# A change to a kernel

A Trainium2 kernel in raw Bass. Each change is traced through the code before it is run; then its result is given, and at the end why.

## The inputs

From the reference program:

~~~python
D_MODEL = 1024
BATCH = 1
SEQ = 128
DEPTH = 2
DEC_BATCH = 1
DEC_SEQ = 256
PAST_LEN = 128
GRID_W = 64
N_EVEN = (DEPTH + 1) // 2
N_ODD = DEPTH // 2
N_MOD = 6
EPS = 1e-6
SSD_HEADDIM = 64
SSD_HEADS = D_MODEL // SSD_HEADDIM
D_SSD = SSD_HEADS * SSD_HEADDIM
SSD_GROUPS = 4
SSD_STATE = 128
SSD_CHUNK = 128
CONV_W = 5
CONV_CH = D_SSD + 2 * SSD_GROUPS * SSD_STATE
D_SGU = D_MODEL
SGU_GROUPS = 4
SGU_GDIM = D_SGU // SGU_GROUPS
SGU_CHUNK = 128
IN_COLS = D_SSD + CONV_CH + 2 * SSD_HEADS + 2 * D_SGU
MLA_HEADS = 8
Q_RANK = 384
KV_RANK = 256
QK_NOPE = 128
QK_ROPE = 64
V_HEAD = 128
QK_DIM = QK_NOPE + QK_ROPE
ROPE_AXIS = QK_ROPE // 2
ROPE_THETA = 10000.0
Q_BLOCK = 128
D_FF = 2816
N_EXPERTS = 8
TOP_K = 2
MOE_BLOCK = 128
kernel_name = 'hybrid_ssd_sgu_mla_dit_step'
~~~

The reference program's inputs, by name, type and shape:

~~~text
x_prompt: float32 [1, 128, 1024]
x_sample: float32 [1, 256, 1024]
c: float32 [1, 1024]
state_ssm: float32 [1, 1, 2, 16, 64, 128]
cache_ckv: float32 [1, 1, 128, 256]
cache_kpe: float32 [1, 1, 128, 64]
c_ctx: float32 [1024]
w_mod: float32 [2, 1024, 6144]
b_mod: float32 [2, 6144]
w_in: float32 [1, 1024, 5152]
conv_w: float32 [1, 5, 2048]
conv_b: float32 [1, 2048]
dt_bias: float32 [1, 2, 16]
a_log: float32 [1, 2, 16]
d_skip: float32 [1, 16]
ssd_norm: float32 [1, 1024]
sgu_norm: float32 [1, 1024]
w_sp: float32 [1, 4, 128, 128]
b_sp: float32 [1, 4, 128]
w_out: float32 [1, 2048, 1024]
ffn_w_gate: float32 [1, 1024, 2816]
ffn_w_up: float32 [1, 1024, 2816]
ffn_w_down: float32 [1, 2816, 1024]
w_dq: float32 [1, 1024, 384]
q_a_norm: float32 [1, 384]
w_uq: float32 [1, 384, 1536]
w_dkv: float32 [1, 1024, 320]
kv_a_norm: float32 [1, 256]
w_ukv: float32 [1, 256, 2048]
q_norm: float32 [1, 192]
k_norm: float32 [1, 192]
w_o: float32 [1, 1024, 1024]
router: float32 [1, 1024, 8]
moe_w_gate: float32 [1, 8, 1024, 2816]
moe_w_up: float32 [1, 8, 1024, 2816]
moe_w_down: float32 [1, 8, 2816, 1024]
~~~

## The kernel

This version passes the check below. Parts that the changes do not touch are left out, as marked.

~~~python
from contextlib import ExitStack
import numpy as np
import concourse.bass as bass
from concourse import mybir
F32 = mybir.dt.float32
I32 = mybir.dt.int32
U32 = mybir.dt.uint32
ACT = mybir.ActivationFunctionType
ALU = mybir.AluOpType
AXX = mybir.AxisListType.X
P = 128
D = 1024
KT = D // P
NT = 3
TOK = NT * P
# ... lines 16 to 19 left out
HPG = HEADS // GROUPS
# ... lines 21 to 27 left out
MH, QR, KVR, NOPE, ROPE, VH = 8, 384, 256, 128, 64, 128
# ... lines 29 to 37 left out
BANKS = 8
# ... lines 39 to 76 left out
def hybrid_trunk(nc, x_prompt, x_sample, c, state_ssm, cache_ckv, cache_kpe, c_ctx, w_mod, b_mod,
# ... lines 78 to 82 left out
    with ctx:
# ... lines 84 to 95 left out
        beyond, before = CST[:, 4 * P:5 * P], CST[:, 5 * P:6 * P]
# ... lines 97 to 162 left out
        (v4_a, kt_a, kp_a, qt_a, qp_a, kq_a, ckvT_a, ckv_a, kpe_a, qaT_a) = lay(
            [KTILES * D, MH * 512, 4 * 512, MH * TOK, 4 * TOK, 2 * MH * QK, 2 * 512, KTILES * KVR, KTILES * ROPE, 3 * TOK])
        VV = v4_a.rearrange("p (k n) -> p k n", k=KTILES)
        kTn = kt_a.rearrange("p (h t) -> p h t", h=MH)
        kTr = kp_a.rearrange("p (h t) -> p h t", h=4)
        qTn = qt_a.rearrange("p (h t) -> p h t", h=MH)
        qTr = qp_a.rearrange("p (h t) -> p h t", h=4)
        kq_v = kq_a.rearrange("p (b n) -> p b n", b=2)
        KQN = kq_v[:, :, 0:D].rearrange("p b (h n) -> p b h n", h=MH)
        KQR = kq_v[:, :, D:].rearrange("p b (h n) -> p b h n", h=MH)
# ... lines 173 to 178 left out
        junk = xn_a[:, 1152:1152 + MH * QK]
        rt = xn_a[:, 1152:1152 + 1024].rearrange("p (b h a m) -> p b h a m", b=4, h=MH, a=2)
        PR = kq_a[:, 0:4 * TOK].rearrange("p (b n) -> p b n", b=4)
        PT = [kq_a[:, 4 * TOK:4 * TOK + 896]] + [xn_a[:, 896 * n:896 * n + 896] for n in range(3)]
# ... lines 183 to 244 left out
        PSUM = [ctx.enter_context(nc.psum_tensor(f"bank{b}", [P, 512], F32)) for b in range(BANKS)]
# ... lines 246 to 249 left out
        bank_full = [sem(f"bank_full{b}") for b in range(BANKS)]
        bank_free = [sem(f"bank_free{b}") for b in range(BANKS)]
# ... lines 252 to 269 left out
        mx_ready, pr_ready = sems("mx_ready", "pr_ready")
# ... lines 271 to 278 left out
        MOD_GROUP = {"scan": [(0, j) for j in range(4, 10)],
                     "ffn": [(0, 10), (0, 11)] + [(1, j) for j in range(5)],
                     "mla": [(1, j) for j in range(5, 12)]}
# ... lines 282 to 294 left out
        def ff_chunks(label, wg, wu, wd):
            for j, (f0, n) in enumerate(GU):
                chunk((label, "gu", j), (0, kmaj(wg)[:, :, P * f0:P * (f0 + n)]),
                      (2048, kmaj(wu)[:, :, P * f0:P * (f0 + n)]))
                if label == "ffn" and j < 5:
# ... lines 300 to 319 left out
        ff_chunks("ffn", ffn_w_gate[0], ffn_w_up[0], ffn_w_down[0])
# ... lines 321 to 336 left out
        def part(label, k, n, at=0):
            return ring[:, where[label][0], at:at + k * n].rearrange("p (k n) -> p k n", k=k)
        def pair_chunks(j):
            return [("ffn", "gu", i) for i, (f0, _) in enumerate(GU) if f0 // 2 == j]
# ... lines 341 to 348 left out
        fills, place, turn = [0] * BANKS, {}, [0]
# ... lines 350 to 360 left out
        MOE_PLACE, MOE_PER = {}, [0] * BANKS
        for n, label in enumerate(MOE_FILLS):
            MOE_PER[(n + 6) % BANKS] += 1
            MOE_PLACE[label] = ((n + 6) % BANKS, MOE_PER[(n + 6) % BANKS])
        for label, b in ((("y", 0, 0), 2), (("y", 0, 1), 3), (("y", 1, 0), 0), (("y", 1, 1), 1), (("y", 2, 0), 4), (("y", 2, 1), 5),
                         (("T5", 0), 6), (("T5", 1), 7), (("X", 0, 0), 6), (("X", 0, 1), 7)):
            MOE_PER[b] += 1
            MOE_PLACE[label] = (b, MOE_PER[b])
        moe_base = [0] * BANKS
# ... lines 370 to 385 left out
        MOE_CHUNKS = ([(s, j, hk) for j in range(HC) for s in ("g", "u") for hk in range(2)]
                      + [("g", HC, 0), ("u", HC, 0)] + [("d", q, 0) for q in range(NDN)])
        PER = len(MOE_CHUNKS)
        def moe_landed(label, e):
            n = e * PER + MOE_CHUNKS.index(label)
            return mslot_full[n % MRING], 16 * (n // MRING + 1)
        def moe_part(label, e, k):
            return mslot[(e * PER + MOE_CHUNKS.index(label)) % MRING].rearrange("p (k n) -> p k n", k=k)
        TILES = [("k", 3), ("k", 0), ("k", 1), ("k", 2), ("q", 0), ("q", 1), ("q", 2)]
        HEAD_TILES = [(2 * hp + hh, t) for hp in range(MH // 2) for t in range(NT) for hh in range(2)]
        PAIRS_AHEAD = 2
        TURNS = [(t, g) for t in range(NT) for g in range(GROUPS)]
        w_release, sq_at, added = {}, {}, {}
        ROOTS = ([("n", 0), "v", ("y", 0), ("y", 1), ("y", 2), ("n", 1), ("n", 2), ("kq", 0), "ckv", "qa"]
                 + [("kq", i) for i in range(1, 7)] + [("n", 3)])
        def root_at(label):
            n = ROOTS.index(label)
            return n + 1, stat[:, 8 * n:8 * n + 8]
        const_dram = nc.inline_tensor(consts_np, name="tables").ap()
        x_rows = nc.dram_tensor("expert_rows", [ROWS, D], F32, kind="Internal").ap()
        y_rows = nc.dram_tensor("expert_out", [ROWS, D], F32, kind="Internal").ap()
        y_halves = y_rows.rearrange("r (h d) -> (r h) d", h=2)
        y_quarters = y_rows.rearrange("r (h d) -> (r h) d", h=4)
        block = ctx.enter_context(nc.Block())
        @block.tensor
        def _(pe):
            mm, tp = nc.tensor.matmul, nc.tensor.transpose
            def fill(label, bank=None):
                if bank is None and turn[0] % BANKS == held_bank[0]:
                    turn[0] += 1
                b = turn[0] % BANKS if bank is None else bank
                turn[0] += bank is None
                fills[b] += 1
                place[label] = (b, fills[b])
                if fills[b] > 1:
                    pe.wait_ge(bank_free[b], fills[b] - 1)
                return PSUM[b], bank_full[b]
            def landed(label):
                pe.wait_ge(ring_full[where[label][0]], where[label][1])
            held_bank = [None]
            used = [0]
            def used_amid(label, last):
                used[0] += 1
                last.then_inc(chunk_used, 1)
                released[label] = (chunk_used, used[0])
# ... lines 431 to 438 stand in the diff
                for k, src in enumerate(sources):
                    last = tp(bank[:, k * P:(k + 1) * P], src, ident)
                last.then_inc(full, 1)
            pe.wait_ge(const_loaded, 16)
            pe.wait_ge(banks_zero, 1)
            pe.wait_ge(prow_loaded, 16 * 8)
            bank, full = fill("col")
            tp(bank[:, 0:112], praw[0:112, 0, :], ident[0:112, 0:112])
            tp(bank[:, 112:223], praw[0:111, 1, :], ident[0:111, 0:111]).then_inc(full, 1)
            def to_feature_major(n, awake=0):
                for t in range(NT):
                    for half in range(2):
                        blocks(("nt", n, t, half), [XN[:, t, (4 * half + k) * P:(4 * half + k + 1) * P] for k in range(4)],
                               (xn_ready, NT * n + t + 1) if half == 0 else None, awake if t == 0 else 0)
            def ht_ready(n):
                for t in range(NT):
                    pe.wait_ge(*drained(("nt", n, t, 0)))
                    pe.wait_ge(*drained(("nt", n, t, 1)))
            def mod_rows(layer, j, at=None, n=0):
                label = ("mod", layer, j)
                bank, full = fill(("mr", layer, j), at)
                keep_awake(bank, n)
                landed(label)
                w = part(label, KT, 512)
                for k in range(KT):
                    q = 32 * (k % 4)
                    last = mm(bank[q:q + 2, :], sv[:, :, k], w[:, k, :], start=(k < 4), stop=(k >= 4))
                last.then_inc(full, 1)
                released[label] = filled(("mr", layer, j))
            def mod_columns(layer, j, at=None):
                pe.wait_ge(*drained(("mr", layer, j)))
                bank, full = fill(("mc", layer, j), at)
                side = MOD_ORDER.index(j) % 2
                for m in range(4):
                    last = mm(bank[:, 2 * m:2 * m + 2], mrow[:, side, m * P:(m + 1) * P], pick[:, 0:2], start=True, stop=True)
                last.then_inc(full, 1)
            def mod_grouped(name, layer, j):
                label, group = ("mod", layer, j), MOD_GROUP[name]
                n = group.index((layer, j))
                landed(label)
                w = part(label, KT, 512)
                if n == 0:
                    pe.wait_ge(svz_ready, 1)
                    bank, full = fill(("mr", name))
                    held_bank[0] = place["mr", name][0]
                bank = PSUM[held_bank[0]]
                for k in range(KT):
                    q = 32 * (k % 4)
                    last = mm(bank[q:q + 32, :], svz[:, k, 30 - 2 * n:62 - 2 * n], w[:, k, :],
                              start=(n == 0 and k < 4), stop=(n == len(group) - 1 and k >= 4))
                if n < len(group) - 1:
                    used_amid(label, last)
# ... lines 491 to 500 stand in the diff
                last.then_inc(full, 1)
            def gate_rows(layer, which, n, sides=(0, 1)):
                pe.wait_ge(mod_ready, MOD_READY[layer, which])
                for s in sides:
                    for half in range(2):
                        bank, full = fill(("gb", n, s, half))
                        for k in range(4):
                            m = which * KT + 4 * half + k
                            last = tp(bank[:, k * P:(k + 1) * P], modT[:, layer, m, s:s + 1].to_broadcast([P, P]), ident)
                        last.then_inc(full, 1)
            def token_major(name, label, lhs, kt, width):
                landed(label)
                w = part(label, kt, width)
                for t in range(NT):
                    bank, full = fill((name, t))
                    for k in range(kt):
                        last = mm(bank[:, 0:width], lhs[:, k, t * P:(t + 1) * P], w[:, k, :], start=(k == 0), stop=(k == kt - 1))
                    last.then_inc(full, 1)
                released[label] = filled((name, NT - 1))
            pe.wait_ge(sv_ready, 1)
            def first_rows(half):
                for t in range(NT):
                    pe.wait_ge(xn_ready, t + 1)
                    blocks(("nt", 0, t, half), [XN[:, t, (4 * half + k) * P:(4 * half + k + 1) * P] for k in range(4)])
            mod_rows(0, 0)
            mod_columns(0, 0)
            mod_rows(0, 2, n=7)
            first_rows(0)
            mod_columns(0, 2)
            begun = [fill(("xbc", m, "p")) for m in range(4)]
            spare = turn[0] % BANKS
            turn[0] += 1
            keep_awake(begun[0][0], 7)
            for t in range(NT):
                pe.wait_ge(*drained(("nt", 0, t, 0)))
            landed(("xbc", 0))
            w = part(("xbc", 0), KT, 512)
            def begin(m):
                for k in range(4):
                    mm(begun[m][0][:, 0:TOK], w[:, k, m * P:(m + 1) * P], HT[:, k, :], start=(k == 0), stop=False)
            begin(0)
            begin(1)
            mod_rows(0, 1, spare)
            begin(2)
            mod_columns(0, 1, spare)
# ... lines 546 to 549 left out
            for j in range(4):
# ... lines 551 to 557 left out
                for m in range(4):
                    bank, full = begun[m] if j == 0 else fill(("xbc", 4 * j + m, "p"))
# ... lines 560 to 563 left out
                if j == 0:
                    pe.wait_ge(wsp_loaded, 16)
                    blocks("wsp", [praw[:, 2 + g, :] for g in range(SGRP)])
                if j == 2:
                    pe.wait_ge(small_loaded, 16 * 15)
                    bank, full = fill("dt_lanes")
# ... lines 570 to 574 left out
            bank, full = fill("dt")
# ... lines 576 to 582 left out
            for t in range(NT):
                pe.wait_ge(vn_ready, t + 1)
                for half in range(2):
                    bank, full = fill(("sg", t, half))
# ... lines 587 to 591 left out
            for t in range(NT):
                for q in range(3):
                    blocks(("xs", t, q), [CV[:, 4 * q + k, TOK0[t]:TOK0[t] + P] for k in range(4)])
            pe.wait_ge(dta_ready, 1)
            bank, full = fill("cs")
# ... lines 597 to 602 left out
            for t in range(NT):
                bank, full = fill(("cb", t))
# ... lines 605 to 608 left out
            for d in range(2):
                for half in range(2):
                    blocks(("st", d, half), [st_raw[:, d, 4 * half + k, :] for k in range(4)])
            def z_tile(j, t):
# ... lines 613 to 615 left out
                bank, full = fill((("z", j, "p"), t))
# ... lines 617 to 622 left out
            for d in range(2):
                pe.wait_ge(xde_ready, d + 1)
                for half in range(2):
                    bank, full = fill(("cst", d, half))
# ... lines 627 to 630 left out
            def state_output(t, d):
                for half in range(2):
                    bank, full = fill(("off", t, d, half))
# ... lines 634 to 643 left out
            for d in range(2):
                pe.wait_ge(xde_ready, 3 + d)
                for half in range(2):
                    bank, full = fill(("own", d, half))
# ... lines 648 to 652 left out
            def decays(i):
                bank, full = fill(("sc", i))
# ... lines 655 to 665 left out
            for i, (t, g) in enumerate(TURNS):
                if i + 1 < len(TURNS):
                    decays(i + 1)
                if i in SCAN_MODS:
                    mod_grouped("scan", 0, SCAN_MODS[i])
                if g % 2 == 0:
                    bank, full = fill(("y", t, g // 2))
                pe.wait_ge(wm_ready, i + 1)
                for h in range(HPG):
                    hh = HPG * g + h
                    last = mm(bank[:, (hh % 8) * HD:(hh % 8 + 1) * HD], EW[:, i % 2, h * P:(h + 1) * P],
                              XS[:, t, hh * HD:(hh + 1) * HD], start=True, stop=True)
# ... lines 678 to 683 left out
            mod_group_columns("scan")
            for t in range(NT):
                for half in range(2):
                    blocks(("yu", t, half), [U[:, t, (4 * half + k) * P:(4 * half + k + 1) * P] for k in range(4)])
# ... lines 688 to 691 left out
            for t in range(2):
                for half in range(2):
                    pe.wait_ge(*drained(("yu", t, half)))
                bank, full = fill((("wout", 0, "p"), t))
# ... lines 696 to 698 left out
            for t in range(NT):
                pe.wait_ge(yn_ready, t + 1)
                for half in range(2):
                    blocks(("yy", t, half), [Y[:, t, (4 * half + k) * P:(4 * half + k + 1) * P] for k in range(4)])
# ... lines 703 to 712 left out
            bank, full = fill((("wout", 0, "p"), 2))
# ... lines 714 to 719 left out
            for j in (10, 11):
                mod_grouped("ffn", 0, j)
            to_feature_major(1)
            first_plain = fill(("plain", 0))
# ... lines 724 to 729 left out
            def plain_products(n):
                bank, full = first_plain if n == 0 else fill(("plain", n))
                half_product(bank, 0, quarter_w(n, 0, 0), quarter_x(0, 0), True, False)
                half_product(bank, HTOK, quarter_w(n, 0, 1), quarter_x(1, 0), False, True).then_inc(full, 1)
            def summed_products(n):
                sums = wsum[:, n % 3]
                bank, full = fill(("ends", n))
# ... lines 737 to 741 left out
                bank, full = fill(("mid", n))
                half_product(bank, 0, sums[:, 1], xsum[:, 1], True, True).then_inc(full, 1)
                bank, full = fill(("both", n))
                half_product(bank, 0, sums[:, 0], xsum[:, 0], True, False)
                half_product(bank, HTOK, sums[:, 2], xsum[:, 2], False, True).then_inc(full, 1)
            for j in range(PAIRS):
# ... lines 748 to 760 left out
                if j < 5:
                    mod_grouped("ffn", 1, j)
                if j == 7:
                    mod_group_columns("ffn")
# ... lines 765 to 767 left out
            for dp in range(4):
                banks = [fill(("down", dp, t)) for t in range(NT)]
                for fh in range(2):
                    label = ("ffn", "dn", dp, fh)
                    landed(label)
                    w = part(label, FH, 256)
                    for t in range(NT):
                        for f in range(FH):
                            last = mm(banks[t][0][:, 0:256], aT[:, FH * fh + f, t * P:(t + 1) * P], w[:, f, :],
                                      start=(fh == 0 and f == 0), stop=(fh == 1 and f == FH - 1))
                        if fh == 1:
                            last.then_inc(banks[t][1], 1)
                    if fh == 0:
                        used_amid(label, last)
                    else:
                        released[label] = filled(("down", dp, NT - 1))
            for j in (5, 6):
                mod_grouped("mla", 1, j)
            to_feature_major(2)
            pe.wait_ge(cache_loaded, 32)
            def turn_ckv(t):
                blocks(("ckvT", t), [ckv[:, t, k * P:(k + 1) * P] for k in range(2)])
            turn_ckv(3)
            mod_grouped("mla", 1, 7)
            def expand(i):
                kind, t = TILES[i]
                if kind == "k":
                    if i == 0:
                        landed("ukv")
                    pe.wait_ge(*drained(("ckvT", t)))
                    w = part("ukv", 2, 2048)
                    for j in range(4):
                        bank, full = fill(("kv", t, j))
                        for k in range(2):
                            last = mm(bank[:, :], ckvT[:, k, t * P:(t + 1) * P], w[:, k, 512 * j:512 * j + 512], start=(k == 0), stop=(k == 1))
                        last.then_inc(full, 1)
                    released["ukv"] = filled(("kv", t, 3))
                else:
                    pe.wait_ge(*drained(("qaT", t)))
                    for j in range(4):
                        if t == 0 and j % 2 == 0:
                            landed(("uq", j // 2))
                        w = part(("uq", j // 2), 3, 768)
                        bank, full = fill(("q", t, j))
                        for k in range(3):
                            last = mm(bank[:, 0:384], qaT[:, k, t * P:(t + 1) * P], w[:, k, 384 * (j % 2):384 * (j % 2) + 384], start=(k == 0), stop=(k == 2))
                        last.then_inc(full, 1)
                        released[("uq", j // 2)] = filled(("q", t, j))
            expand(0)
            ht_ready(2)
            token_major("dkv_p", "dkv", HT, KT, KVR + ROPE)
            token_major("dq_p", "dq", HT, KT, QR)
            for t in range(NT):
                pe.wait_ge(ckv_ready, t + 1)
                turn_ckv(t)
            for t in range(NT):
                blocks(("qaT", t), [qa[:, t, k * P:(k + 1) * P] for k in range(3)], (qa_ready, t + 1), 5 if t == 0 else 0)
            for i in range(len(TILES)):
# ... lines 826 to 832 stand in the diff
                    blocks(("hT", i, q), [KQN[:, i % 2, 4 * q + k, :] for k in range(4)],
                           (kq_ready, i + 1) if q == 0 else None, 4 if last_k else 0)
                blocks(("hT", i, 2), [kq_v[:, i % 2, D + k * P:D + (k + 1) * P] for k in range(4)])
# ... lines 836 to 845 stand in the diff
                    r = 64 * hh
                    mm(banks[hh][0][:, 0:kn], qTr[r:r + 64, h // 2, t * P:(t + 1) * P], kTr[r:r + 64, h // 2, k0:k0 + kn],
                       start=False, stop=True).then_inc(banks[hh][1], 1)
# ... lines 849 to 855 stand in the diff
                              start=(k == 0), stop=(k == 2))
# ... lines 857 to 870 stand in the diff
            for h in range(MH):
                pe.wait_ge(*drained(("o", h)))
            for j, (_, w_) in enumerate(WO_COLS):
                token_major(("wo", j, "p"), ("wo", j), OT, KT, w_)
            gate_rows(1, 5, 3, (0,))
            first_ahead = pe.mark_branch_hint_location()
            to_feature_major(3, 5)
            bank, full = fill("lg_lanes")
            keep_awake(bank, 3)
            ht_ready(3)
            for k in range(KT):
                q = 32 * (k % 4)
                last = mm(bank[q:q + 8, 0:TOK], wrt[:, k, :], HT[:, k, :], start=(k < 4), stop=(k >= 4))
            last.then_inc(full, 1)
            def rows_again(t):
                for half in range(2):
                    blocks(("h2", t, half), [HT[:, 4 * half + k, t * P:(t + 1) * P] for k in range(4)])
            rows_again(0)
            pe.wait_ge(*drained("lg_lanes"))
            bank, full = fill("lg")
            for t in range(NT):
                last = mm(bank[:, 8 * t:8 * t + 8], lg_lanes[:, t * P:(t + 1) * P], pick[:, 0:NE], start=True, stop=True)
            last.then_inc(full, 1)
            rows_again(1)
            bank, full = fill("rank")
            keep_awake(bank, 3)
            pe.wait_ge(sel_ready, 1)
            tiles = sel.rearrange("p t e -> p (t e)")
            mm(bank[:, 0:24], before, tiles, start=True, stop=False)
            mm(bank[:, 24:48], ones, tiles, start=False, stop=False)
            mm(bank[:, 8:24], ones, tiles[:, 0:16], start=False, stop=False)
            mm(bank[:, 16:24], ones, tiles[:, 0:8], start=False, stop=True).then_inc(full, 1)
            rows_again(2)
            for t in range(2):
                pe.wait_ge(*drained(("h2", t, 0)))
                pe.wait_ge(*drained(("h2", t, 1)))
            pe.wait_ge(ps_ready, 1)
            for q in range(2):
                bank, full = fill(("ga0", q))
                for t in range(NT):
                    if q == 0 and t == 2:
                        pe.wait_ge(*drained(("h2", 2, 0)))
                        pe.wait_ge(*drained(("h2", 2, 1)))
                    for k in range(4):
                        last = mm(bank[:, k * P:(k + 1) * P], H2[:, t, (4 * q + k) * P:(4 * q + k + 1) * P], PS[:, t, :],
                                  start=(t == 0 and k == 0), stop=(t == NT - 1 and k == 3))
                last.then_inc(full, 1)
            gate_rows(1, 5, 3, (1,))
            for b in range(BANKS):
# ... lines 920 to 1095 left out
            def output(e, pieces):
                banks = {}
                for q in range(NDN):
# ... lines 1099 to 1111 left out
                    for i in (range(len(pieces)) if q == 0 else reversed(range(len(pieces)))):
                        w = pieces[i][1]
                        if q == 0:
                            for h in range(halves(w)):
                                banks[i, h] = moe_fill(("y", i, h), e)
                        for f in (2 * q, 2 * q + 1):
                            if f % 4 == 0:
                                pe.wait_ge(*moe_drained(("T", f // 4, i) if f // 4 < HC else ("T5", i // 2), e))
                            if w == 96:
                                last = output_96(banks[i, 0], banks[i, 1], act_of(f, i, w), wt[:, f % 2, :], f)
                                continue
                            for h in range(2):
                                out = banks[i, h][0][0:w, :] if w > 64 else banks[i, 0][0][h * w:(h + 1) * w, :]
# ... lines 1125 to 1127 left out
                                if f == FT - 1 and w > 64:
                                    last.then_inc(banks[i, h][1], 1)
                            if f == FT - 1 and w == 64:
                                last.then_inc(banks[i, 0][1], 1)
# ... lines 1132 to 1202 left out
        def _(act):
# ... lines 1204 to 1224 left out
            def mod_row(layer, j):
                n = MOD_ORDER.index(j)
                if n >= 2:
                    act.wait_ge(*filled(("mc", layer, MOD_ORDER[n - 2])))
                evacuate(("mr", layer, j), [(mrow[:, n % 2, :], bank_of(("mr", layer, j))[:, :])])
            def mod_group(name, before_it):
                act.wait_ge(*filled(before_it))
                evacuate(("mr", name), [(mrow[:, 0, :], bank_of(("mr", name))[:, :])])
# ... lines 1233 to 1369 left out
            mod_group("scan", ("sc", len(TURNS) - 1))
# ... lines 1371 to 1389 left out
            for j in range(PAIRS):
# ... lines 1391 to 1399 left out
                if j == 5:
                    mod_group("ffn", ("mc", "scan"))
# ... lines 1402 to 1409 left out
            def expanded(i):
# ... lines 1411 to 1422 left out
                if kind == "k":
                    if t == 3:
                        act.wait_ge(cache_loaded, 32)
                    else:
                        act.wait_ge(ckv_ready, 3)
                    copy(KQR[:, i % 2, :, :], kpe[:, t, :].unsqueeze(1).broadcast_to([P, MH, ROPE])).then_inc(kpe_ready, 1)
                    act.wait_ge(kpe_ready, i + 1)
                for j in range(4):
                    act.wait_ge(*drained((kind if kind == "q" else "kv", t, j)))
                if i > 0:
                    act.wait_ge(kq_ready, i)
                squares[0] += 1
                sq_at[("kq", i)] = squares[0]
                act_fn(junk, kq_v[:, i % 2, :], ACT.Square).then_inc(sq_done, 1)
                root(("kq", i), MH)
            def turned(i):
                kind, t = TILES[i]
                n_to, r_to = (kTn, kTr) if kind == "k" else (qTn, qTr)
                gain = 0 if kind == "k" else 1
                act.wait_ge(*filled(("hT", i, 0)))
                act_fn(n_to[:, 0:4, t * P:(t + 1) * P], bank_of(("hT", i, 0))[:, :].rearrange("p (k t) -> p k t", k=4), ACT.Copy,
                       scale=gcol[:, gain:gain + 1]).then_inc(drained(("hT", i, 0))[0], 1)
                act.wait_ge(*filled(("hT", i, 2)))
                act_fn(r_to[:, :, t * P:(t + 1) * P], bank_of(("hT", i, 2))[:, :].rearrange("p (k t) -> p k t", k=4), ACT.Copy,
                       scale=1.0 if t in (1, 2) else gcol[:, 2 + gain:3 + gain]).then_inc(drained(("hT", i, 2))[0], 1)
            ckv_turned(3)
            expanded(0)
            for t in range(NT):
                evacuate(("dkv_p", t), [(ckv[:, t, :], bank_of(("dkv_p", t))[:, 0:KVR]), (kpe[:, t, :], bank_of(("dkv_p", t))[:, KVR:KVR + ROPE])])
            for t in range(NT):
                act.wait_ge(*drained(("dkv_p", t)))
                square_sum("ckv", t, ckv[:, t, :], kq_v[:, 1, 0:KVR])
            root("ckv", NT)
            for t in range(NT):
                evacuate(("dq_p", t), [(qa[:, t, :], bank_of(("dq_p", t))[:, 0:QR])])
            for t in range(NT):
                act.wait_ge(*drained(("dq_p", t)))
                square_sum("qa", t, qa[:, t, :], kq_v[:, 1, KVR:KVR + QR])
            root("qa", NT)
            for t in range(NT):
                ckv_turned(t)
            for t in range(NT):
                label = ("qaT", t)
                act.wait_ge(*filled(label))
                for k in range(3):
                    last = act_fn(qaT[:, k, t * P:(t + 1) * P], bank_of(label)[:, k * P:(k + 1) * P], ACT.Copy, scale=qanc[:, k:k + 1])
                last.then_inc(drained(label)[0], 1)
            act.wait_ge(sq_done, squares[0])
# ... lines 1471 to 1477 stand in the diff
                b = bank_of(("pT", n))
                if t == 0:
                    pair = (PT[h % 4][:, 0:P], b[:, 0:P])
                else:
                    pair = (PT[h % 4][:, P:896].rearrange("p (k q) -> p k q", k=3)[:, :, (t - 1) * P:t * P],
                            b[:, 0:TOK].rearrange("p (k q) -> p k q", k=3))
                evacuate(("pT", n), [pair])
            for n, (h, t) in enumerate(HEAD_TILES):
                kn = P if t == 0 else TOK
                act.wait_ge(mx_ready, n + 1)
                if n >= 4:
                    act.wait_ge(*filled(("pT", n - 4)))
                act_fn(PR[:, n % 4, 0:kn], bank_of(("s", n))[:, 0:kn], ACT.Exp, bias=nmx[:, n:n + 1], scale=QK ** -0.5,
# ... lines 1491 to 1496 stand in the diff
            norm_squares(3)
            root(("n", 3), NT)
            gates(3, (0,))
            modulated(3, 1, 3)
            evacuate("lg_lanes", [(lg_lanes, bank_of("lg_lanes")[:, 0:TOK])])
            for t in range(NT):
                evacuate(("h2", t, 0), [(H2[:, t, 0:512], bank_of(("h2", t, 0))[:, :])])
            evacuate(("ga0", 0), [(xe[:, 0, 0:4, :].rearrange("p k t -> p (k t)"), bank_of(("ga0", 0))[:, :])])
            gates(3, (1,))
            act.wait_ge(ex8_arg, 1)
            act_fn(gpair[:, 0:3], gpair[:, 0:3], ACT.Exp).then_inc(ex8_ready, 1)
            def moe_evacuate(label, e, out, in_):
                act.wait_ge(*moe_filled(label, e))
                copy(out, in_).then_inc(moe_drained(label, e)[0], 1)
            def rows_turned(i, e):
                moe_evacuate(("X", i, 0), e, xe[:, i, 0:4, :].rearrange("p k t -> p (k t)"), moe_bank_of(("X", i, 0))[:, :])
            def gated(j, i, e):
                act.wait_ge(*moe_filled(("g", j, i), e))
                act_fn(sgm[:, j % 2, i, :], moe_bank_of(("g", j, i))[:, :], ACT.Silu).then_inc(moe_drained(("g", j, i), e)[0], 1)
            for e in range(NE):
                gated(0, 0, e)
                for i in (1, 2):
                    rows_turned(i, e)
                for i in (1, 2):
                    gated(0, i, e)
                for j in range(1, HC):
                    for i in range(NPIECE):
                        gated(j, i, e)
                    for i in range(NPIECE):
                        at = ((j - 1) * NPIECE + i) * 512
                        moe_evacuate(("T", j - 1, i), e, act_a[:, at:at + 512], moe_bank_of(("T", j - 1, i))[:, :])
                for i in range(NPIECE):
                    act.wait_ge(*moe_filled(("gu5", i), e))
                    act_fn(sgm[:, HC % 2, i, 0:256], moe_bank_of(("gu5", i))[:, 0:256], ACT.Silu).then_inc(sg5_ready, 1)
                for i in range(NPIECE):
                    at = ((HC - 1) * NPIECE + i) * 512
                    moe_evacuate(("T", HC - 1, i), e, act_a[:, at:at + 512], moe_bank_of(("T", HC - 1, i))[:, :])
                at = HC * NPIECE * 512
                moe_evacuate(("T5", 0), e, act_a[:, at:at + 512], moe_bank_of(("T5", 0))[:, :])
                moe_evacuate(("T5", 1), e, act_a[:, at + 512:at + 768], moe_bank_of(("T5", 1))[:, 0:256])
                if e + 1 < NE:
                    rows_turned(0, e)
                if e > 0:
                    act.wait_ge(y_written, 16 * YWRITES * e)
                if e + 1 == NE:
# ... lines 1542 to 1546 left out
        def _(dve):
# ... lines 1548 to 1580 left out
            def add_bias(layer, j):
                label = ("mc", layer, j)
# ... lines 1583 to 1585 left out
            def add_group_bias(name, scales, ready):
                label, n = ("mc", name), 0
# ... lines 1588 to 1601 left out
                dve.wait_ge(mod_ready, ready)
# ... lines 1603 to 1626 left out
            for b in range(BANKS):
# ... lines 1628 to 1636 left out
            def first_scales(js, half):
                for j in js:
                    add_bias(0, j)
                for j in js:
                    dve.wait_ge(*drained(("mc", 0, j)))
# ... lines 1642 to 1839 left out
            for n in range(FT):
# ... lines 1841 to 1843 left out
                if n % 2 == 1:
# ... lines 1845 to 1848 left out
                    if j == 7:
                        add_group_bias("ffn", ((1, 1),), 3)
# ... lines 1851 to 1855 left out
            def head_norm(i):
# ... lines 1857 to 1860 left out
                then(v.tensor_reduce(cols, junk[:, 0:D].rearrange("p (h n) -> p h n", h=MH), AXX, ALU.add))
                hr = small[:, 256:264]
                then(v.tensor_reduce(hr, junk[:, D:].rearrange("p (h n) -> p h n", h=MH), AXX, ALU.add))
                then(v.tensor_tensor(cols, cols, hr, ALU.add))
                r = inverse_root(("kq", i), MH, QK)
                gain = kn_r if kind == "k" else qn_r
                r8 = r[:, 0:MH].unsqueeze(2)
                v.tensor_tensor(KQN[:, b, :, :], KQN[:, b, :, :], r8.broadcast_to([P, MH, NOPE]), ALU.mult)
                last = v.tensor_tensor(KQR[:, b, :, :], KQR[:, b, :, :], r8.broadcast_to([P, MH, ROPE]), ALU.mult)
# ... lines 1870 to 1873 left out
                then(v.tensor_tensor(KQR[:, b, :, :], KQR[:, b, :, :], gain[:, NOPE:].unsqueeze(1).broadcast_to([P, MH, ROPE]), ALU.mult))
                pe_ = KQR[:, b, :, :].rearrange("p h (a f m) -> p h a f m", a=2, f=2)
                x1, x2 = pe_[:, :, :, 0, :], pe_[:, :, :, 1, :]
                co = cosT[t - 1].unsqueeze(1).broadcast_to([P, MH, 2, 16])
                si = sinT[t - 1].unsqueeze(1).broadcast_to([P, MH, 2, 16])
                v.tensor_tensor(rt[:, 0], x1, co, ALU.mult)
                v.tensor_tensor(rt[:, 1], x2, si, ALU.mult)
                v.tensor_tensor(rt[:, 2], x1, si, ALU.mult)
                then(v.tensor_tensor(rt[:, 3], x2, co, ALU.mult))
                v.tensor_tensor(x1, rt[:, 0], rt[:, 1], ALU.subtract)
                v.tensor_tensor(x2, rt[:, 2], rt[:, 3], ALU.add).then_inc(kq_ready, 1)
            def turned(i):
                kind, t = TILES[i]
                n_to = kTn if kind == "k" else qTn
                label = ("hT", i, 1)
                dve.wait_ge(*filled(label))
                v.tensor_scalar(n_to[:, 4:8, t * P:(t + 1) * P], bank_of(label)[:, :].rearrange("p (k t) -> p k t", k=4),
                                gcol[:, 0:1] if kind == "k" else gcol[:, 1:2], None, ALU.mult).then_inc(drained(label)[0], 1)
            head_norm(0)
            dve.wait_ge(sq_done, sq_at["ckv"])
            r = inverse_root("ckv", NT, KVR)
            for t in range(NT):
                v.scalar_tensor_tensor(ckv[:, t, :], ckv[:, t, :], r[:, t:t + 1], kvn_r, ALU.mult, ALU.mult).then_inc(ckv_ready, 1)
            dve.wait_ge(sq_done, sq_at["qa"])
            r = inverse_root("qa", NT, QR)
            for t in range(NT):
                v.tensor_scalar(qa[:, t, :], qa[:, t, :], r[:, t:t + 1], None, ALU.mult).then_inc(qa_ready, 1)
            for i in range(1, len(TILES)):
                head_norm(i)
                turned(i - 1)
            turned(len(TILES) - 1)
            def maximum(n):
                h, t = HEAD_TILES[n]
                kn = P if t == 0 else TOK
                dve.wait_ge(*filled(("s", n)))
                then(v.reduce_max(nmx[:, n:n + 1], bank_of(("s", n))[:, 0:kn], AXX))
                v.tensor_scalar(nmx[:, n:n + 1], nmx[:, n:n + 1], -QK ** -0.5, None, ALU.mult).then_inc(mx_ready, 1)
            def head_out(h):
                dve.wait_ge(*filled(("o", h)))
                v.tensor_copy(OT[:, h, :], bank_of(("o", h))[:, 0:TOK]).then_inc(drained(("o", h))[0], 1)
            maximum(0)
            maximum(1)
            for n, (h, t) in enumerate(HEAD_TILES):
                kn = P if t == 0 else TOK
                if n + 2 < len(HEAD_TILES):
                    maximum(n + 2)
                dve.wait_ge(*drained(("s", n)))
# ... lines 1921 to 1931 stand in the diff
                gated_update("wo", j, n0, w_, j == len(WO_COLS) - 1, 2)
            dve.wait_ge(x_updated, 3 * NT)
            normalise(3)
            modulated(3, 1, 3)
            dve.wait_ge(*filled("lg"))
            v.tensor_copy(lg, bank_of("lg")[:, 0:24].rearrange("p (t e) -> p t e", t=NT)).then_inc(drained("lg")[0], 1)
            dve.wait_ge(*drained("lg"))
            for t in range(NT):
                last = v.max(top[:, t, :], lg[:, t, :])
            then(last)
            for t in range(NT):
                last = v.max_index(idxu[:, t, :], top[:, t, :], lg[:, t, :])
            then(last)
            then(v.tensor_copy(idxf, idxu[:, :, :]))
            for t in range(NT):
                v.tensor_scalar(oh1[:, t, :], iota[:, 0:8], idxf[:, t, 0:1], None, ALU.is_equal)
                last = v.tensor_scalar(sel[:, t, :], iota[:, 0:8], idxf[:, t, 1:2], None, ALU.is_equal)
            then(last)
            v.tensor_tensor(sel, sel, oh1, ALU.add).then_inc(sel_ready, 1)
            v.memset(rank, -1.0)
            for n, w_ in enumerate(WIDTHS[:-1]):
                v.memset(limits[:, n:n + 1], float(w_))
            v.memset(key[:, 0:1], float(NE * ROWS))
            v.tensor_tensor(gpair[:, 0:3], top[:, :, 1], top[:, :, 0], ALU.subtract).then_inc(ex8_arg, 1)
            for t in range(2):
                dve.wait_ge(*filled(("h2", t, 1)))
                v.tensor_copy(H2[:, t, 512:1024], bank_of(("h2", t, 1))[:, :]).then_inc(drained(("h2", t, 1))[0], 1)
            dve.wait_ge(ex8_arg, 1)
            dve.wait_ge(*filled("rank"))
            then(v.scalar_tensor_tensor(rank[:, :, 0:8], bank_of("rank")[:, 0:24].rearrange("p (t e) -> p t e", t=NT), 1.0, sel, ALU.add, ALU.mult))
            v.tensor_reduce(cnt, bank_of("rank")[:, 24:48].rearrange("p (t e) -> p e t", t=NT), AXX, ALU.add).then_inc(drained("rank")[0], 1)
            then(v.tensor_scalar(rank[:, :, 0:8], rank[:, :, 0:8], -1.0, None, ALU.add))
            for t in range(NT):
                last = v.tensor_scalar(PS[:, t, :], iota, rank[:, t, 0:1], None, ALU.is_equal)
            last.then_inc(ps_ready, 1)
            dve.wait_ge(*filled(("h2", 2, 1)))
            v.tensor_copy(H2[:, 2, 512:1024], bank_of(("h2", 2, 1))[:, :]).then_inc(drained(("h2", 2, 1))[0], 1)
            dve.wait_ge(*drained("rank"))
            def other(a):
                return a.unsqueeze(1).broadcast_to([P, NE, NE])
            def own(a):
                return a.unsqueeze(2).broadcast_to([P, NE, NE])
            then(v.scalar_tensor_tensor(key[:, 1:8], cnt[:, 1:8], float(NE), iota[:, 1:8], ALU.mult, ALU.subtract))
            then(v.tensor_tensor(versus, other(key), own(key), ALU.is_gt))
            then(v.tensor_reduce(beaten, versus, AXX, ALU.add))
# ... lines 1977 to 2129 left out
        def _(pool):
# ... lines 2131 to 2154 left out
            pool.wait_ge(*filled(("mc", 0, MOD_ORDER[3])))
# ... lines 2156 to 2232 left out
        def _(sp):
# ... lines 2234 to 2251 left out
            sp.dma_start(st_raw, state_ssm[0, 0].rearrange("d (i hh) q n -> (hh q) d i n", hh=2)).then_inc(st_loaded, 16)
# ... lines 2253 to 2258 left out
            for d in range(2):
                sp.wait_ge(*drained(("cst", d, 0)))
                sp.wait_ge(*drained(("cst", d, 1)))
                sp.dma_start(new_state[0, 0, d].rearrange("(i hh) q n -> (hh q) i n", hh=2), cst[:, d, :, :]).then_inc(state_out, 16)
# ... lines 2263 to 2289 left out
            sp.wait_ge(*drained(("mc", "mla")))
# ... lines 2291 to 2293 left out
            sp.wait_ge(*filled(("pT", len(HEAD_TILES) - 1)))
# ... lines 2295 to 2340 left out
~~~

## The check

Each version is built for the chip and then run in the instruction-level simulator with its race detector on. The run must end, and the outputs must be finite and agree with the reference within bounds. A version can fail by a data race, a semaphore race, a deadlock, NaN or inf, wrong values, a read of memory that it has not written, or a refusal by the build. The simulator fills memory that was never written with NaN and refuses most reads of bytes that still belong to an earlier tile.

## Change 1, to the kernel above

~~~diff
--- before.py
+++ after.py
@@ -431,8 +431,8 @@
             def keep_awake(bank, n):
                 for _ in range(n):
                     mm(bank[:, 0:2 * P], ident, CST[:, 0:2 * P], start=True, stop=True)
-            def blocks(label, sources, ready=None, n=0):
-                bank, full = fill(label)
+            def blocks(label, sources, ready=None, n=0, at=None):
+                bank, full = fill(label, at)
                 if ready is not None:
                     keep_awake(bank, n)
                     pe.wait_ge(*ready)
@@ -491,10 +491,10 @@
                 else:
                     last.then_inc(bank_full[held_bank[0]], 1)
                     released[label] = filled(("mr", name))
-            def mod_group_columns(name):
+            def mod_group_columns(name, at=None):
                 pe.wait_ge(*drained(("mr", name)))
                 held_bank[0] = None
-                bank, full = fill(("mc", name))
+                bank, full = fill(("mc", name), at)
                 n = 2 * len(MOD_GROUP[name])
                 for m in range(4):
                     last = mm(bank[:, 32 * m:32 * m + n], mrow[:, 0, m * P:(m + 1) * P], pick[:, 0:n], start=True, stop=True)
@@ -826,7 +826,7 @@
                 if i + 1 < len(TILES):
                     expand(i + 1)
                 if i == len(TILES) - 1:
-                    for j in (8, 9, 10, 11):
+                    for j in (8, 9):
                         mod_grouped("mla", 1, j)
                 last_k = i + 1 < len(TILES) and TILES[i + 1][0] == "k" and all(kind == "q" for kind, _ in TILES[i + 2:])
                 for q in range(2):
@@ -836,10 +836,12 @@
             for i in range(len(TILES)):
                 for q in range(3):
                     pe.wait_ge(*drained(("hT", i, q)))
+            others = [b for b in range(BANKS) if b != held_bank[0]]
+            score_banks, turned_banks, out_bank = others[0:4], others[4:6], others[6]
             def scores(pair):
                 h, t = HEAD_TILES[2 * pair]
                 k0, kn = (0, P) if t == 0 else (P, 3 * P)
-                banks = [fill(("s", 2 * pair + hh)) for hh in range(2)]
+                banks = [fill(("s", 2 * pair + hh), score_banks[(2 * pair + hh) % 4]) for hh in range(2)]
                 for hh in range(2):
                     mm(banks[hh][0][:, 0:kn], qTn[:, h + hh, t * P:(t + 1) * P], kTn[:, h + hh, k0:k0 + kn], start=True, stop=False)
                 for hh in range(2):
@@ -849,7 +851,7 @@
             def values(h):
                 for t in range(NT):
                     pe.wait_ge(*drained(("pT", HEAD_TILES.index((h, t)))))
-                bank, full = fill(("o", h))
+                bank, full = fill(("o", h), out_bank)
                 mm(bank[:, 0:P], VV[:, 0, h * VH:(h + 1) * VH], PT[h % 4][:, 0:P], start=True, stop=True)
                 for k in range(3):
                     last = mm(bank[:, P:3 * P], VV[:, 1 + k, h * VH:(h + 1) * VH], PT[h % 4][:, P + 256 * k:P + 256 * k + 256],
@@ -857,14 +859,16 @@
                 last.then_inc(full, 1)
             for pair in range(PAIRS_AHEAD):
                 scores(pair)
-            mod_group_columns("mla")
             for n, (h, t) in enumerate(HEAD_TILES):
                 if n % 2 == 0 and n // 2 + PAIRS_AHEAD < len(HEAD_TILES) // 2:
                     scores(n // 2 + PAIRS_AHEAD)
-                blocks(("pT", n), [PR[:, n % 4, k * P:(k + 1) * P] for k in range(1 if t == 0 else 3)], (pr_ready, n + 1), 3 if n == 3 else 0)
-                if t == 1 and h % 2 == 1 and h > 1:
-                    values(h - 3)
-                    values(h - 2)
+                if n in (2, 6):
+                    mod_grouped("mla", 1, 10 if n == 2 else 11)
+                if n == 10:
+                    mod_group_columns("mla", out_bank)
+                blocks(("pT", n), [PR[:, n % 4, k * P:(k + 1) * P] for k in range(1 if t == 0 else 3)], (pr_ready, n + 1), 0, turned_banks[n % 2])
+                if t > 0 and h % 2 == 1 and h > 1:
+                    values(h - 4 + t)
             gate_rows(1, 2, 2)
             values(MH - 2)
             values(MH - 1)
@@ -1471,7 +1475,6 @@
             for i in range(1, len(TILES)):
                 expanded(i)
                 turned(i - 1)
-            mod_group("mla", ("mc", "ffn"))
             turned(len(TILES) - 1)
             def probs_turned(n):
                 h, t = HEAD_TILES[n]
@@ -1491,6 +1494,8 @@
                        accum_out=psum_[:, n:n + 1]).then_inc(drained(("s", n))[0], 1)
                 if n >= 2:
                     probs_turned(n - 2)
+                if n == 7:
+                    mod_group("mla", ("mc", "ffn"))
             probs_turned(len(HEAD_TILES) - 2)
             probs_turned(len(HEAD_TILES) - 1)
             gates(2)
@@ -1921,11 +1926,13 @@
                 then(v.reciprocal(psum_[:, n:n + 1], psum_[:, n:n + 1]))
                 pr = PR[:, n % 4, 0:kn]
                 v.tensor_scalar(pr, pr, psum_[:, n:n + 1], None, ALU.mult).then_inc(pr_ready, 1)
-                if n == 4:
+                if n == 11:
                     add_group_bias("mla", ((1, 4),), 4)
-                if t == 2 and h % 2 == 1 and h > 1:
+                if t == 2 and h % 2 == 0 and h > 0:
+                    head_out(h - 2)
+                if t == 0 and h % 2 == 0 and h > 2:
                     head_out(h - 3)
-                    head_out(h - 2)
+            head_out(MH - 3)
             head_out(MH - 2)
             head_out(MH - 1)
             for j, (n0, w_) in enumerate(WO_COLS):
~~~

### Trace

1. Hunks in order.
   - `blocks` and `mod_group_columns` gain `at`, passed to `fill`.
   - Mod chunks 10 and 11 leave the last-tile place.
   - `others` takes seven banks apart from `held_bank[0]`: four for scores, two for `pT`, one for `o` and `("mc","mla")`.
   - `scores` and `values` use fixed banks.
   - In the PE loop, `mod_grouped` 10/11 go to n = 2/6, the columns to n = 10, `keep_awake` goes, and one `values` runs per tile at t = 1 and t = 2.
   - ACT `mod_group("mla")` moves after exp 7.
   - DVE bias moves from n = 4 to n = 11, and the `head_out` calls are spread out, with `head_out(MH - 3)` after the loop.

2. Tile numbers: n = 6·hp + 2·t + hh, h = 2·hp + hh, n = 0..23. So 0=(0,0), 9=(3,1), 10=(2,2), 11=(3,2), 12=(4,0), 13=(5,0), 15=(5,1), 17=(5,2), 21=(7,1), 23=(7,2).
   `values(h - 4 + t)` with h odd and above 1 gives n=9→0, 11→1, 15→2, 17→3, 21→4, 23→5, then 6 and 7. Each head occurs once.
   `head_out`: t==2, h even gives n=10→0, 16→2, 22→4; t==0, h even above 2 gives n=12→1, 18→3; the tail gives 5, 6, 7. Each head occurs once, in the order of the `o` fills.

3. Is `held_bank[0]` an integer when `others` is built? `mod_grouped("mla", 1, 5)` sets it, and only `mod_group_columns` clears it, now at n = 10. So `others` has seven banks, none of them the held one. No rotating fill happens between there and n = 10. The open group (start at n=0 of the group only, stop at chunk 11) therefore has its bank to itself. The Trainium skill says a `first_mm` clears only its own 2 KiB bank, so score, `pT` and `o` matmuls in other banks cannot clear its bits. For chunk 10, group index 5 gives the svz slice 20:52; for 11, index 6 gives 18:50. Both are 32 wide, as before.

4. Score banks: tile n uses `score_banks[n % 4]`. At even PE n, `scores(n//2+2)` fills tiles n+4 and n+5 and waits for s n and s n+1 to drain. Can exp n+1 be reached before PE does `pT` n? It waits `mx_ready >= n+2` and `filled(("pT", n-3))`. `maximum(n+1)` stands at DVE step n-1, ahead of that step's own wait. Before exp n+1, ACT does `probs_turned(n-2)`, whose fill is on PE before n. First trip n=0: exp 0 and 1 need only scores 0 and 1. Last, n=18: tiles 22, 23 wait for exp 18, 19, which wait for `pT` 14, 15. No cycle.
   `maximum` reads the same bank before `mx_ready`, and exp drains it after that, so the refill follows both readers.
   The two 64-row matmuls of a pair go to different banks because 2·pair and 2·pair+1 differ mod 4. The row-tile rule for one bank is kept.

5. Turned banks: `pT` n waits for `pT` n-2 drained, which is `probs_turned(n-2)`, right after exp n on ACT. Exp n needs `pT` n-4 and mx n+1, both earlier. With n=23, `probs_turned(21)` follows exp 23, whose `pT` 19 is issued. This closes. `PR[:, n % 4]` is rewritten by exp n after `filled(("pT", n-4))`, which is a PE completion after that tile's DVE multiply.

6. `PT[h % 4]`: `probs_turned` has no wait on values, only on its own `pT` fill. Is values(h-4) ahead of it on PE? `pT` 12 (h=4) comes after values(0) at n=9; `pT` 13 (h=5) comes after values(1) at n=11; `pT` 18 after values(2) at 15; `pT` 19 after values(3) at 17. The skill's TensorE page has matmuls completing in program order, so `filled` of the later transpose covers the reads. Delaying values(1) from 9 to 11 leaves two tiles of slack before 13.
   The other way: values(1) waits for the drains of `pT` 1, 3, 5, all earlier.

7. Held group hand-off. Chunk 11 at PE n=6 puts the increment on `bank_full[held]`. PE reaches it after scores(5), which needs exp 6 and 7. ACT's `mod_group` stands after exp 7 and `probs_turned(5)`, so exp 7 is not behind it. `pT` 5 was issued before n=6. ACT then waits `("mc","ffn")`, long filled, and copies to `mrow[:, 0, :]`. PE n=8 needs exp 8 and 9, which come after that copy; the copy needs only PE n=6. No cycle.

8. Output bank order on PE: o0 (n=9), mc mla (10), o1 (11), o2 (15), o3 (17), o4 (21), o5 (23), o6, o7.
   mc mla waits for o0 drained: DVE `head_out(0)` at n=10, needing `maximum(12)` (scores issued at PE n=8) and exp 10 (`pT` 6, mx 11). Neither lies after PE's wait. This was the narrowest place so far: had `maximum(12)` needed scores of n=10, those too are ahead of the columns.
   o1 waits for mc mla drained: DVE n=11 `add_group_bias`, whose wait for filled mc mla is met at PE 10. DVE issues `pr_ready` 12 before the bias, so PE's `pT` 11 is not stuck.
   o2 at 15 waits for `head_out(1)` at DVE 12, needing s14 (PE 10) and o1. o3 at 17 waits for `head_out(2)` at DVE 16, needing s18 (PE 14). o4 waits for DVE 18, o5 for DVE 22. o6 waits for the tail `head_out(5)`, and o7 for `head_out(6)`.
   Each drain is ordered before the next fill, so counts on that `bank_free` cannot be met by a foreign increment even with DVE the sole drainer here. Correction: the bank may earlier have been drained by ACT, but the fill's own wait orders that too.

9. The tail: `gate_rows(1, 2, 2)` takes four rotating banks before values(6). If one is the output bank, it waits for o5, drained by DVE after its loop, and values(6) waits for ACT `gates(2)`, which follows `probs_turned(23)`. The body of `gates` is left out; the gate rows themselves need `mod_ready` from DVE n=11. If one is a turned bank, ACT drains it before `gates(2)`. The held bank was drained at ACT n=7. Later rotating fills still reuse a bank eight fills apart, merely starting elsewhere. The lines after `for b in range(BANKS):` that carry counts into the expert phase are left out.

10. Ring release: chunk 10's `used_amid` still follows 8 and 9 in PE order, so `chunk_used` values keep their order. Chunks needed by PE between n=0 and n=11 are only mod 10 and 11; `wo` comes last. The load order lines are left out. SP's wait on drained `("mc","mla")` is met at DVE n=11 and leads only to a wait for the last `pT` and unseen lines. That is late but not circular in the print.

11. Storage: does something overwrite svz or `mrow` before the later reads? Besides the mod group's own copy to `mrow` and its bias, ACT and DVE write PR, PT, `nmx`, `psum_`, `OT` in the stretch. PR and PT lie in `kq_a` and `xn_a`, which were rewritten by norms while svz stayed live. The first `OT` write waits for filled o0 (PE 9), after chunk 11's svz reads (PE 6). `mrow` is read at PE 10, beside `head_out(0)`; the layout of `mrow` and `OT` is left out, and nothing printed shows them sharing bytes.
    Operands: the columns write 14 wide at 32·m, up to 110, within one bank; `o` reads 0:384, all rewritten by its own matmuls after the columns. `keep_awake` with n = 0 emits nothing, which only touches the PE clock.

12. Weighing: no printed line gives a cycle, an unordered reuse or a lost tile. The riskiest new access is the single output bank shared by o0, mc mla and o1; `pe.wait_ge(bank_free[b], fills[b] - 1)` with `head_out(0)` at DVE n=10 and the bias at n=11 closes it. What remains is in unseen lines: the storage layout, the SP loads and the bank counts handed to the experts. The forecast is that the version passes.

Verdict before the run: it passes the check (chance of passing: 87 in 100).

### Result

The version passed the check. It also gave the right result on a Trainium2 chip.

## Why change 1 passed

A near version deadlocked:

~~~text
DeadlockException: Deadlock detected!
simulate(): machine quiescent with 27 timeline(s) still parked — deadlock:
  core 0 I-2886: parked on SemWait { wait: SyncWait { sync_type: semaphore, id: 133, ant_name: Some("bank_free7"), wait_mode: sem_ge_imm, wait_value: Some(43), wait_reg: None }, receive_overhead_ns: 29 }
  core 0 I-38995: parked on SemWait { wait: SyncWait { sync_type: semaphore, id: 123, ant_name: Some("bank_full5"), wait_mode: sem_ge_imm, wait_value: Some(48), wait_reg: None }, receive_overhead_ns: 8 }
[cut]
~~~

From that version to this one:

~~~diff
--- before.py
+++ after.py
@@ -868,7 +868,6 @@
                     mod_group_columns("mla", out_bank)
                 blocks(("pT", n), [PR[:, n % 4, k * P:(k + 1) * P] for k in range(1 if t == 0 else 3)], (pr_ready, n + 1), 0, turned_banks[n % 2])
-                if t == 1 and h % 2 == 1 and h > 1:
-                    values(h - 3)
-                    values(h - 2)
+                if t > 0 and h % 2 == 1 and h > 1:
+                    values(h - 4 + t)
             gate_rows(1, 2, 2)
             values(MH - 2)
@@ -1930,7 +1929,9 @@
                 if n == 11:
                     add_group_bias("mla", ((1, 4),), 4)
-                if t == 2 and h % 2 == 1 and h > 1:
+                if t == 2 and h % 2 == 0 and h > 0:
+                    head_out(h - 2)
+                if t == 0 and h % 2 == 0 and h > 2:
                     head_out(h - 3)
-                    head_out(h - 2)
+            head_out(MH - 3)
             head_out(MH - 2)
             head_out(MH - 1)
~~~

The tightest place is the single output bank, filled in PE order by `o` 0, `("mc", "mla")`, then `o` 1. Each `fill` waits with `pe.wait_ge(bank_free[b], fills[b] - 1)`, so DVE must drain in the same order. In this version `values(h - 4 + t)` gives head 0 at n=9 and head 1 at n=11, with the columns between them at n=10. On DVE, `if t == 2 and h % 2 == 0 and h > 0:` runs `head_out(0)` at n=10, ahead of the bias at n=11.

The near version issued `values(0)` and `values(1)` together at n=9. `values(1)` waited for `head_out(0)`, which DVE reached only at n=11, after `add_group_bias("mla", ((1, 4),), 4)`. That call drains `("mc", name)`, so it has to wait for the columns (the line with the wait is left out), which PE issues at n=10, behind the blocked `values(1)`. The result is a cycle.

The message fits. The wait on `bank_free7` for 43 is likely PE's fill for `o` 1. The wait on `bank_full5` for 48 is likely ACT in `probs_turned(10)`, whose transposes PE never issued. Banks 5 and 7 match `turned_banks[0]` and `out_bank` if the held bank is 4 or lower. The DVE wait is not in the printed part. The rule comes from the code.

The trace in hindsight. Step 8 decided it: it walked the output bank fill by fill, placing `head_out(0)` at DVE n=10 before the bias at n=11, which is exactly what the near version lacked. Steps 2, 4, 5, 6 and 7 recount correctly: tile numbers, score waits, `pT` waits, `PT` reuse and the hand-off after exp 7. One wording in step 11 is wrong: the `mrow` read at PE 10 is not beside `head_out(0)` but after it, because the columns' fill waits for `o` 0 to be drained, as step 8 says. Shared bytes would thus have been overwritten before the read, so that step rests wholly on the left-out layout. Steps 9, 10 and 11 rested partly on left-out lines: the body of `gates`, the bank counts for the experts, the load order, and the layout of `mrow` and `OT`. The simulator pass shows no fault from them under the check. For the chip, only the correct result on a Trainium2 chip speaks.

To carry over. When several results are moved onto one fixed PSUM bank, list the fills in PE order and the drains in the draining engine's order, including any other wait that stands before a drain, such as the bias here. A drain placed behind a wait for a later fill of that bank closes a cycle.
